# A change to a kernel

A Trainium2 kernel in raw Bass. Each change is traced through the code before it is run; then its result is given, and at the end why.

## The inputs

From the reference program:

~~~python
D_MODEL = 1024
BATCH = 1
SEQ = 512
DEPTH = 2
CHUNK = 64
Q_BLOCK = 128
N_MIXERS = 2
N_CONV_LAYERS = (DEPTH + 1) // 2
N_ATTN_LAYERS = DEPTH // 2
CONV_WIDTH = 31
N_HEADS = 8
HEAD_DIM = D_MODEL // N_HEADS // 2
V_DIM = 2 * HEAD_DIM
N_GROUPS = 4
EXPERTS_PER_GROUP = 8
N_EXPERTS = N_GROUPS * EXPERTS_PER_GROUP
TOP_K = 2
D_EXPERT = D_MODEL // 2
ROW_BLOCK = 256
EPS = 1e-6
kernel_name = "hybrid_conv_diffattn_hmoe"
_drawn_inputs = setup_inputs
def setup_inputs(seed: int = 0) -> dict:
    key = jax.random.key(seed)
    ks = iter(jax.random.split(key, 32))
    f32 = jnp.float32
    def nrm(shape, scale):
        return jax.random.normal(next(ks), shape, f32) * scale
    def gain(shape):
        return 1.0 + nrm(shape, 0.02)
    D, NC, NA = D_MODEL, N_CONV_LAYERS, N_ATTN_LAYERS
    return {
        "x": nrm((BATCH, SEQ, D), 1.0),
        "norm1_g": gain((DEPTH, D)),
        "norm2_g": gain((DEPTH, D)),
        "conv_w_in": nrm((NC, D, 2 * D), D ** -0.5),
        "conv_b_in": nrm((NC, 2 * D), 0.02),
        "conv_dw": nrm((NC, CONV_WIDTH, D), CONV_WIDTH ** -0.5),
        "conv_dw_b": nrm((NC, D), 0.02),
        "conv_ln_g": gain((NC, D)),
        "conv_ln_b": nrm((NC, D), 0.02),
        "conv_w_out": nrm((NC, D, D), D ** -0.5),
        "conv_b_out": nrm((NC, D), 0.02),
        "attn_w_qkv": nrm((NA, D, 3 * D), D ** -0.5),
        "attn_q_g": gain((NA, HEAD_DIM)),
        "attn_k_g": gain((NA, HEAD_DIM)),
        "attn_lq1": nrm((NA, HEAD_DIM), 0.1),
        "attn_lk1": nrm((NA, HEAD_DIM), 0.1),
        "attn_lq2": nrm((NA, HEAD_DIM), 0.1),
        "attn_lk2": nrm((NA, HEAD_DIM), 0.1),
        "attn_subln_g": gain((NA, V_DIM)),
        "attn_w_o": nrm((NA, D, D), D ** -0.5),
        "moe_w_grp": nrm((DEPTH, D, N_GROUPS), D ** -0.5),
        "moe_b_grp": nrm((DEPTH, N_GROUPS), 0.01),
        "moe_w_exp": nrm((DEPTH, D, N_EXPERTS), D ** -0.5),
        "moe_b_exp": nrm((DEPTH, N_EXPERTS), 0.01),
        "moe_w1": nrm((DEPTH, N_EXPERTS, D, D_EXPERT), D ** -0.5),
        "moe_w3": nrm((DEPTH, N_EXPERTS, D, D_EXPERT), D ** -0.5),
        "moe_w2": nrm((DEPTH, N_EXPERTS, D_EXPERT, D), D_EXPERT ** -0.5),
    }
def setup_inputs(seed=0):
    import zlib
    import numpy as np
    out = dict(_drawn_inputs(seed))
    spreads = {}
    factors = {'attn_q_g': 4.045,
     'attn_k_g': 3.078,
     'attn_lq1': 5.234,
     'attn_subln_g': 2.832,
     'moe_b_grp': 8.0,
     'moe_b_exp': 3.95}
    for name, (base, spread) in spreads.items():
        noise = np.random.default_rng([zlib.crc32(name.encode()), seed]).standard_normal(out[name].shape)
        drawn = base * np.exp(spread * noise) if base else spread * noise
        out[name] = __import__('jax').numpy.asarray(drawn.astype(out[name].dtype))
    for name, factor in factors.items():
        out[name] = (out[name] * factor).astype(out[name].dtype)
    return out
~~~

## The kernel

This version passes the check below. Parts that the changes do not touch are left out, as marked.

~~~python
import math
from contextlib import ExitStack
import concourse.bass as bass
from concourse import mybir
F32 = mybir.dt.float32
F16 = mybir.dt.float16
BF16 = mybir.dt.bfloat16
I32 = mybir.dt.int32
ALU = mybir.AluOpType
ACT = mybir.ActivationFunctionType
AX = mybir.AxisListType
P = 128
D = 1024
T = 512
NT = T // P
NC = D // P
EPS = 1e-6
TAPS = 31
# ... lines 19 to 25 left out
EXPERTS = GROUPS * PER_GROUP
D_EXPERT = 512
ROUTES = GROUPS + EXPERTS
SLOTS = 64
ASSIGN = 2 * T
OVER = (ASSIGN - 1) // (SLOTS + 1)
TILES = EXPERTS + OVER
STEPS = T // SLOTS - 1
# ... lines 34 to 40 stand in the diff
MOE_UNITS = 3 * (EXPERTS - 1)
FIRST = (0, MIX_UNITS[0] + MOE_UNITS)
ROUTE_LOADS = 16 * (12 + 6 * LAYERS)
LAMBDA_INIT = 0.8 - 0.6 * math.exp(-0.3 * 1)
def trunk(nc, x, norm1_g, norm2_g, conv_w_in, conv_b_in, conv_dw, conv_dw_b, conv_ln_g, conv_ln_b,
# ... lines 46 to 49 left out
    def sb(name, shape, dt=F32):
        return ctx.enter_context(nc.sbuf_tensor(name, shape, dt))
    def sem(name):
        return ctx.enter_context(nc.semaphore(name))
    with ctx:
        x_res = sb("x_res", [P, NT, D])
        hT = sb("hT", [P, NC, T])
        ring = sb("ring", [P, RING, UNIT])
        area1 = sb("area1", [P, UNIT])
        area2 = sb("area2", [P, UNIT])
        area3 = sb("area3", [P, UNIT])
        scratch = sb("scratch", [P, 5632])
        ident = sb("ident", [P, P])
        ones = sb("ones", [P, P])
        halves = sb("halves", [P, P])
        iota_slot = sb("iota_slot", [P, P])
        iota_tile = sb("iota_tile", [P, TILES])
# ... lines 67 to 74 stand in the diff
        ones16 = sb("ones16", [P, P], F16)
        before16 = sb("before16", [P, P], F16)
        norm_g = sb("norm_g", [P, 2 * LAYERS, NC])
        w_route = sb("w_route", [P, LAYERS, NC, ROUTES])
        b_route = sb("b_route", [1, LAYERS, ROUTES])
        chan = sb("chan", [P, NC, TAPS + 5])
        qk_g = sb("qk_g", [P, 2])
        sub_g = sb("sub_g", [P, 1])
        lam_in = sb("lam_in", [P, 4, HEAD_DIM])
        small = sb("small", [P, 64])
        gates = sb("gates", [P, 2, NT])
# ... lines 86 to 98 stand in the diff
        consts_ready, params_loaded, x_loaded = sem("consts_ready"), sem("params_loaded"), [sem(f"x_loaded{t}") for t in range(NT)]
        gain_loaded, route_loaded = sem("gain_loaded"), sem("route_loaded")
        unit_loaded = [sem(f"unit_loaded{i}") for i in range(RING)]
        extra_loaded = [sem(f"extra_loaded{k}") for k in range(3)]
        dve_chain, dve_taps = sem("dve_chain"), sem("dve_taps")
        act_chain = sem("act_chain")
        pool_chain = sem("pool_chain")
        ssq_done, std_done, xn_done = sem("ssq_done"), sem("std_done"), sem("xn_done")
        rstd_done = sem("rstd_done")
        xt_ready, xt_taken = sem("xt_ready"), sem("xt_taken")
        x_done = sem("x_done")
        chan_ready, chan_taken = sem("chan_ready"), sem("chan_taken")
        glu_ready, gate_done, u_done = sem("glu_ready"), sem("gate_done"), sem("u_done")
        tap_made, tap_added, conv_done, sq_done = sem("tap_made"), sem("tap_added"), sem("conv_done"), sem("sq_done")
        stats_ready, ln_var, ln_std, ln_x, ln_done = sem("stats_ready"), sem("ln_var"), sem("ln_std"), sem("ln_x"), sem("ln_done")
        mix_ready = sem("mix_ready")
        xn_stored, logits_ready, exp_in, exp_done = sem("xn_stored"), sem("logits_ready"), sem("exp_in"), sem("exp_done")
        picks_done, ranks_ready, hot_done, lists_ready, lists_done = (
            sem("picks_done"), sem("ranks_ready"), sem("hot_done"), sem("lists_ready"), sem("lists_done"))
        qk_ready, qk_sq, qk_ss, qk_root, qk_rec, qk_rs_ready, qk_scaled, qk_done = (
            sem("qk_ready"), sem("qk_sq"), sem("qk_ss"), sem("qk_root"), sem("qk_rec"), sem("qk_rs_ready"),
            sem("qk_scaled"), sem("qk_done"))
        v_ready, v_done = sem("v_ready"), sem("v_done")
        s_ready, m_done, p_done, a_done = sem("s_ready"), sem("m_done"), sem("p_done"), sem("a_done")
        aT_ready, aT_done, o_ready, o_done, o_sq = sem("aT_ready"), sem("aT_done"), sem("o_ready"), sem("o_done"), sem("o_sq")
        on_std, on_done, oT_ready, oT_done = sem("on_std"), sem("on_done"), sem("oT_ready"), sem("oT_done")
        lam_sum, lam_exp = sem("lam_sum"), sem("lam_exp")
        names = ("xT_ready", "xT_taken", "up_ready", "silu_done", "h_done", "hid_ready", "hid_taken", "y_ready", "y_taken")
# ... lines 127 to 133 stand in the diff
        over_w2 = [sem(f"over_w2{l}") for l in range(LAYERS)]
        at_copied = [sem(f"at_copied{l}") for l in range(LAYERS)]
# ... lines 136 to 142 stand in the diff
        block = ctx.enter_context(nc.Block())
        def unit(n):
            return ring[:, n % RING, :]
# ... lines 146 to 160 left out
        PAD = TAPS - 1
        u_buf = [scratch[:, b * (T + PAD):(b + 1) * (T + PAD)] for b in range(2)]
        base = 2 * (T + PAD)
# ... lines 164 to 175 left out
        y_sb = [scratch[:, 4608 + s * 512:5120 + s * 512] for s in range(2)]
        extra_units = (area3[:], hT[:].rearrange("p c t -> p (c t)"), area1[:])
        ahead_unit = area2[:]
        r2 = lambda a, n: scratch[:, 3264 + a:3264 + a + n]
# ... lines 180 to 186 left out
        both = r2(768, 64).bitcast(F16).rearrange("p (t e) -> p t e", t=NT)
# ... lines 188 to 192 left out
        cmp = r2(1152, EXPERTS * STEPS)
        g_eq = r2(1376, NT * GROUPS).rearrange("p (t g) -> p t g", t=NT)
        g_cand = r2(1392, NT * GROUPS).rearrange("p (t g) -> p t g", t=NT)
        g_dif = r2(1408, NT * GROUPS).rearrange("p (t g) -> p t g", t=NT)
        g_exp = r2(1424, NT * GROUPS).rearrange("p (t g) -> p t g", t=NT)
        v4 = lambda k: r2(1440 + NT * k, NT)
# ... lines 199 to 211 stand in the diff
        oh = [r.rearrange("p (b f) -> p b f", b=NT) for r in ring3[6:8]]
        oT = area2[:].rearrange("p (h t) -> p h t", h=HEADS)
        qk_sqb = [area1[:, c * T:(c + 1) * T] for c in range(2)]
        qk_rs_wide = [area1[:, (4 + c) * T:(5 + c) * T] for c in range(2)]
        qk_g_sb = [area1[:, (2 + c) * T:(3 + c) * T] for c in range(2)]
        p_sb = [scratch[:, b * 1024:(b + 1) * 1024].rearrange("p (c k) -> p c k", c=2) for b in range(3)]
# ... lines 218 to 245 left out
        N_PRE = (0, 2)
        N_MOE = (1, 3)
        @block.sync
        def _(sp):
            def load_unit(dst, halves, done):
                for h in range(2):
                    sp.dma_start(dst[h], halves[h]).then_inc(done, 16)
# ... lines 253 to 258 left out
            def moe_weights(l, freed, meanwhile):
# ... lines 260 to 265 left out
                def load_expert(e, ring_place, freed, count=3):
                    for k, src in enumerate(expert_units(e)[:count]):
                        n = n0 + 3 * ring_place + k
                        sp.wait_ge(*freed[k])
# ... lines 270 to 275 left out
                for k, src in enumerate(expert_units(EXTRA)):
                    sp.wait_ge(*extra_free[k])
                    load_unit(flat_halves(extra_units[k]), src, extra_loaded[k])
                n = n0 + 3 * EXTRA + 2
                sp.wait_ge(xe_loaded[l][1], 16)
# ... lines 281 to 287 left out
                sp.wait_ge(lists_done, l + 1)
                n_over = sp.value_load(ctl[0:1, 0:1], min_val=0, max_val=OVER)
                def over_tile(j, freed=None):
                    e = sp.value_load(ctl[0:1, bass.ds(j + 1, 1)], min_val=0, max_val=EXPERTS - 1)
                    for k, w in enumerate(expert_units(e)):
                        if freed:
                            sp.wait_ge(*freed[k])
# ... lines 295 to 298 left out
                with sp.If(n_over > 1):
                    with sp.Fori(1, n_over) as j:
                        sp.wait_ge(over[l]["y_ready"], j)
# ... lines 302 to 304 left out
            for t in range(NT):
                sp.dma_start(x_res[:, t, :], x[0, t * P:(t + 1) * P, :]).then_inc(x_loaded[t], 16)
                if t == 0:
                    sp.dma_start(norm_g[:, 0, :], norm1_g[0].rearrange("(h p j) -> p h j", h=2, j=4)).then_inc(gain_loaded, 16)
            mix_unit(0, cols_dram(w_in, 0))
            mix_unit(1, cols_dram(w_in, D))
            sp.dma_start(chan_rows[0:TAPS, :], conv_dw[0]).then_inc(params_loaded, 16)
            for r, vec in enumerate((conv_dw_b, conv_ln_g, conv_ln_b)):
                sp.dma_start(chan_rows[TAPS + r:TAPS + r + 1, :], vec).then_inc(params_loaded, 16)
            sp.dma_start(chan_rows[TAPS + 3:TAPS + 5, :], conv_b_in[0].rearrange("(r n) -> r n", r=2)).then_inc(params_loaded, 16)
            sp.dma_start(b_out, conv_b_out).then_inc(params_loaded, 16)
# ... lines 316 to 319 left out
            for n, g in ((1, norm2_g[0]), (2, norm1_g[1]), (3, norm2_g[1])):
                sp.dma_start(norm_g[:, n, :], g.rearrange("(h p j) -> p h j", h=2, j=4)).then_inc(route_loaded, 16)
            for s, (lo, vec) in enumerate(((0, attn_q_g), (64, attn_q_g), (0, attn_k_g), (64, attn_k_g))):
                sp.dma_start(qk_g[lo:lo + 64, s // 2:s // 2 + 1], vec[0].rearrange("(p o) -> p o", o=1)).then_inc(route_loaded, 16)
            sp.dma_start(sub_g[:], attn_subln_g[0].rearrange("(p o) -> p o", o=1)).then_inc(route_loaded, 16)
            for s, vec in enumerate((attn_lq1, attn_lk1, attn_lq2, attn_lk2)):
                sp.dma_start(lam_in[:, s, :], vec.to_broadcast([P, HEAD_DIM])).then_inc(route_loaded, 16)
            for l in range(LAYERS):
                for h in range(2):
                    rows = lambda w: w[l].rearrange("(h p j) n -> p h j n", h=2, j=4)[:, h]
                    sp.dma_start(w_route[:, l, 4 * h:4 * h + 4, 0:GROUPS], rows(moe_w_grp)).then_inc(route_loaded, 16)
                    sp.dma_start(w_route[:, l, 4 * h:4 * h + 4, GROUPS:ROUTES], rows(moe_w_exp)).then_inc(route_loaded, 16)
                sp.dma_start(b_route[:, l, 0:GROUPS], moe_b_grp[l:l + 1, :]).then_inc(route_loaded, 16)
                sp.dma_start(b_route[:, l, GROUPS:ROUTES], moe_b_exp[l:l + 1, :]).then_inc(route_loaded, 16)
            n0 = FIRST[1]
            w_qkv, w_o = attn_w_qkv[0], attn_w_o[0]
            qkv_cols = (0, D, 2 * D, 512, D + 512, 2 * D + 512)
            done = main[0]
            def qkv_unit(n):
                if n >= 3:
                    sp.wait_ge(done["up_ready" if n < 5 else "y_ready"], EXPERTS)
                mix_unit(n0 + n, cols_dram(w_qkv, qkv_cols[n]))
# ... lines 342 to 348 stand in the diff
            for n in range(2):
# ... lines 350 to 358 stand in the diff
            g = nc.gpsimd
            linked = [0]
            def link(ins):
                linked[0] += 1
                ins.then_inc(pool_chain, 1)
# ... lines 364 to 371 stand in the diff
            link(g.memset(halves[0:64, 0:64], 1.0))
            link(g.memset(halves[0:64, 64:P], 0.0))
# ... lines 374 to 376 left out
                link(g.memset(u_buf[b][:, 0:PAD], 0.0))
            link(g.iota(iota_slot[:].rearrange("p (a s) -> p a s", a=2), [[0, 2], [1, SLOTS]], base=0, channel_multiplier=0, allow_small_or_imprecise_dtypes=True))
# ... lines 379 to 385 stand in the diff
            link(g.memset(ones16[:], 1.0))
            link(g.affine_select(out=before16[:], in_=ones16[:], compare_op=ALU.is_gt, fill=0.0, base=0,
                                 pattern=[[1, P]], channel_multiplier=-1))
            g.memset(step_count[:], 0.0).then_inc(consts_ready, 1)
            k = 0
            for ct in range(NC):
                for w in range(1, POOL_TAPS):
# ... lines 393 to 396 left out
                    g.tensor_tensor(pacc[ct % 2], pacc[ct % 2], tap[(k - 1) % TAP_BUFS], ALU.add).then_inc(tap_added, 1)
            def moe_rows(l):
                m, o = main[l], over[l]
                def gather(s, e, wait_at):
                    g.tensor_copy(at_in[:, s:s + 1], rows_in[:, bass.ds(e, 1)]).then_inc(at_copied[l], 1)
                    pool.wait_ge(at_copied[l], wait_at)
                    alone(pool)
# ... lines 404 to 420 stand in the diff
                pool.wait_ge(xn_stored, 16 * NT * (l + 1))
                for s in range(2):
                    gather(s, s, s + 1)
                def next_rows(e, s, wait_at):
# ... lines 425 to 431 stand in the diff
                next_rows(EXPERTS - 1, 1, 2 * EXPERTS - 4)
                scatter(0, EXPERTS - 4, 2 * EXPERTS - 3)
                def over_gather(j):
                    g.tensor_copy(at_in[:, 0:1], rows_in[:, bass.ds(j + EXPERTS, 1)]).then_inc(at_copied_over[l], 1)
                    pool.wait_ge(at_copied_over[l], j * 2 + 1)
                    alone(pool)
                    g.indirect_dma_start(out=xe[0], out_offset=None, in_=xn_dram[l][:, :],
# ... lines 439 to 452 stand in the diff
                    pool.wait_ge(m["xT_ready"], EXPERTS - 1)
                    over_gather(0)
# ... lines 455 to 461 stand in the diff
                        over_gather(j)
                        over_scatter(j)
                g.memset(step_count[:, 0:1], 0.0).then_inc(moe_over, 1)
# ... lines 465 to 467 left out
        def _(act):
            a = nc.scalar
            linked = [0]
            def link(ins):
                linked[0] += 1
                ins.then_inc(act_chain, 1)
# ... lines 474 to 483 stand in the diff
                act.wait_ge(rstd_done, 4 * n + t + 1)
                a.activation(xn[:, t, :], x_res[:, t, :], ACT.Copy, scale=rstd[:, t:t + 1]).then_inc(xn_done, 1)
            for t in range(NT):
                norm_stats(N_PRE[0], t)
                normalise(N_PRE[0], t)
# ... lines 489 to 497 left out
            for ct in range(NC):
# ... lines 499 to 501 left out
                for w in range(POOL_TAPS):
# ... lines 503 to 506 left out
                    a.activation(dst, u_buf[ct % 2][:, w:w + T], ACT.Copy, scale=chan[:, ct, w:w + 1]).then_inc(tap_made, 1)
# ... lines 508 to 514 left out
            for ct in range(NC):
                act.wait_ge(ln_x, ct + 1)
                a.activation(uT[:, ct, :], uT[:, ct, :], ACT.Silu, bias=chan[:, ct, TAPS + 2:TAPS + 3],
                             scale=chan[:, ct, TAPS + 1:TAPS + 2]).then_inc(ln_done, 1)
            def route(l):
                n = N_MOE[l]
                for t in range(NT):
                    norm_stats(n, t)
                    normalise(n, t)
# ... lines 524 to 529 stand in the diff
                a.activation(v4(4), v4(3), ACT.Exp).then_inc(exp_done, 1)
# ... lines 531 to 569 stand in the diff
            for t in range(NT):
                norm_stats(N_PRE[1], t)
                normalise(N_PRE[1], t)
            act.wait_ge(lam_sum, 1)
            a.activation(lam_t[:, 2:4], lam_t[:, 0:2], ACT.Exp).then_inc(lam_exp, 1)
            def qk_square(h, c):
# ... lines 576 to 579 left out
                a.activation(qk_g_sb[c], qk_bank[c][:], ACT.Copy, scale=qk_g[:, c:c + 1]).then_inc(qk_scaled, 1)
            def take_v(h):
# ... lines 582 to 584 left out
                a.activation(vh[h % 2].rearrange("p b f -> p (b f)"), v_bank[:], ACT.Copy).then_inc(v_done, 1)
# ... lines 586 to 601 left out
            def take_aT(i):
# ... lines 603 to 606 left out
                a.activation(aT[i % 2][:, 0:P * (b + 1)], aT_bank[:, 0:P * (b + 1)], ACT.Copy).then_inc(aT_done, 1)
            for h, g, e in attention_steps():
# ... lines 609 to 628 left out
                if e is not None:
                    act.wait_ge(o_sq, NT * (e + 1))
                    cols = slice(NT * e, NT * (e + 1))
                    a.activation(o_std[:, cols], o_ssq[:, cols], ACT.Sqrt, bias=eps[:], scale=1.0 / P).then_inc(on_std, 1)
                if h is not None:
                    act.wait_ge(qk_ss, 2 * (h + 1))
                    a.activation(qk_std, ss_bank, ACT.Sqrt, bias=eps[:], scale=1.0 / HEAD_DIM).then_inc(qk_root, 1)
            route(1)
            act.wait_ge(lists_done, 2)
            experts(1)
        @block.vector
        def _(dve):
            v = nc.vector
            linked = [0]
            def link(ins):
                linked[0] += 1
                ins.then_inc(dve_chain, 1)
                dve.wait_ge(dve_chain, linked[0])
            def invert_rms(n, t):
                dve.wait_ge(std_done, 4 * n + t + 1)
                v.reciprocal(rstd[:, t:t + 1], std[:, t:t + 1]).then_inc(rstd_done, 1)
            def take_hT(n, t):
                for h in range(2):
                    dve.wait_ge(xt_ready, 8 * n + 2 * t + h + 1)
                    v.tensor_tensor(hT[:, 4 * h:4 * h + 4, t * P:(t + 1) * P],
                                    bank[6 + h][:].rearrange("p (j t) -> p j t", j=4),
                                    norm_g[:, n, 4 * h:4 * h + 4].unsqueeze(2).to_broadcast([P, 4, P]),
                                    ALU.mult).then_inc(xt_taken, 1)
# ... lines 657 to 667 left out
            def gated(ct):
# ... lines 669 to 672 left out
                v.scalar_tensor_tensor(ub[:, PAD:PAD + T], bank[2 * (ct % 2)][:], chan[:, ct, TAPS + 3:TAPS + 4], sg[ct % 2],
                                       ALU.add, ALU.mult).then_inc(u_done, 1)
            gated(0)
            for ct in range(NC):
# ... lines 677 to 679 left out
                for k, w in enumerate(range(POOL_TAPS, TAPS)):
# ... lines 681 to 686 left out
                    if k < 2:
                        ins = v.tensor_scalar(acc, ub[:, w:w + T], chan[:, ct, w:w + 1],
                                              chan[:, ct, TAPS:TAPS + 1] if k == 0 else 0.0, ALU.mult, ALU.add)
                    else:
                        ins = v.scalar_tensor_tensor(dst, ub[:, w:w + T], chan[:, ct, w:w + 1], acc, ALU.mult, ALU.add)
                    ins.then_inc(dve_taps, 1)
# ... lines 693 to 699 left out
                v.tensor_tensor(uT[:, ct, :], uT[:, ct, :], last, ALU.add).then_inc(conv_done, 1)
# ... lines 701 to 707 left out
            for ct in range(NC):
                link(v.tensor_tensor(uT[:, ct, :], uT[:, ct, :], ln_mu, ALU.subtract))
                v.tensor_tensor(uT[:, ct, :], uT[:, ct, :], ln_r, ALU.mult).then_inc(ln_x, 1)
            def add_mix(l):
                for t in range(NT):
                    for n in range(2):
# ... lines 714 to 716 left out
                        ins = v.tensor_tensor(xs, xs, mix_bank(l, 2 * t + n)[:], ALU.add)
# ... lines 718 to 721 left out
                        else:
                            ins.then_inc(x_done, 1)
                    invert_rms(N_MOE[l], t)
                take_hT(N_MOE[l], NT - 1)
            def route(l):
                bt = lambda ap, k: ap.unsqueeze(2).to_broadcast([P, ap.shape[1], k])
# ... lines 728 to 755 left out
                v.tensor_tensor(both, pick[0], pick[1], ALU.add).then_inc(picks_done, 1)
# ... lines 757 to 774 left out
                link(v.tensor_reduce(v8(3), cmp_a, AX.X, ALU.add))
                link(v.scalar_tensor_tensor(v8(4), v8(3), -float(SLOTS), v8(1), ALU.mult, ALU.add))
                link(v.tensor_scalar(v8(0), v8(0), 99.0, None, ALU.add))
                link(v.scalar_tensor_tensor(v8(5), v8(3), float(EXPERTS - 1), v8(2), ALU.add, ALU.add))
                link(v.tensor_tensor(v8(5), v8(5), v8(0), ALU.subtract))
                link(v.scalar_tensor_tensor(v8(5), v8(3), 0.0, v8(5), ALU.is_gt, ALU.mult))
# ... lines 781 to 787 stand in the diff
                link(v.tensor_reduce(over_e[0:1, 1:OVER + 1], oc, AX.X, ALU.add))
                link(v.tensor_copy(over_e[0:1, 0:1], tiles_inc[0:1, EXPERTS - 1:EXPERTS]))
                link(v.tensor_scalar(ctl[:], over_e[0:1, :], float(EXPERTS), None, ALU.min))
                dve.wait_ge(exp_done, 2 * l + 1)
                link(v.tensor_reduce(v4(6), g_exp, AX.X, ALU.add))
                dve.wait_ge(exp_done, 2 * l + 2)
                link(v.tensor_scalar(v4(7), v4(4), 1.0, None, ALU.add))
# ... lines 795 to 807 stand in the diff
                v.tensor_tensor(xeT[s].rearrange("p j h k -> p (j h) k"),
                                bank[s][:].rearrange("p (c k) -> p c k", k=SLOTS),
                                gain_jh[n], ALU.mult).then_inc(sems["xT_taken"], 1)
            def hidden(sems, s, e1):
                dve.wait_ge(sems["silu_done"], e1)
                v.tensor_tensor(h_sb[s], s_sb[s][SLOTS:P, :], bank[2 + s][SLOTS:P, :], ALU.mult).then_inc(sems["h_done"], 1)
            def take_hid(sems, s, e1):
                dve.wait_ge(sems["hid_ready"], e1)
                v.tensor_copy(hidT[s].rearrange("p j k -> p (j k)"), bank[4 + s][:, 0:256]).then_inc(sems["hid_taken"], 1)
# ... lines 817 to 821 left out
            def experts(l):
# ... lines 823 to 837 left out
                with dve.If(n_over > 0):
                    with dve.Fori(0, n_over) as j:
# ... lines 840 to 858 stand in the diff
                                   norm_g[:, 2 * l + 1, :].rearrange("p (h j) -> p j h", h=2)))
# ... lines 860 to 867 stand in the diff
            for c in range(2):
                link(v.tensor_tensor(lam_in[:, 2 * c, :], lam_in[:, 2 * c, :], lam_in[:, 2 * c + 1, :], ALU.mult))
                ins = v.tensor_reduce(lam_t[:, c:c + 1], lam_in[:, 2 * c, :], AX.X, ALU.add)
                if c == 0:
                    link(ins)
                else:
                    ins.then_inc(lam_sum, 1)
# ... lines 875 to 881 left out
            def combine(i):
# ... lines 883 to 889 left out
                v.scalar_tensor_tensor(a_sb[i % 2][:, 0:W], p_sb[i % 3][:, 1, 0:W], r1c[:, i:i + 1],
                                       p_sb[i % 3][:, 0, 0:W], ALU.mult, ALU.add).then_inc(a_done, 1)
            def take_o(i):
                h, b = pairs[i]
                dve.wait_ge(o_ready, i + 1)
                v.tensor_scalar(oh[h % 2][:, b, :], o_bank[:, 0:P], o_r[:, i:i + 1], None, ALU.mult).then_inc(o_done, 1)
            def norm_qk(h, c):
                dve.wait_ge(qk_rs_ready, 2 * h + c + 1)
                v.tensor_tensor((qT, kT)[c][h % 2], qk_g_sb[c], rs_bank[c][:], ALU.mult).then_inc(qk_done, 1)
            for h, g, e in attention_steps():
# ... lines 900 to 919 left out
                if e is not None:
# ... lines 921 to 923 left out
                    v.tensor_tensor(oh[e % 2], oh[e % 2], o_rn[:, cols].unsqueeze(2).to_broadcast([P, NT, P]),
                                    ALU.mult).then_inc(on_done, 1)
# ... lines 926 to 931 left out
                if e is not None:
                    dve.wait_ge(oT_ready, e + 1)
                    v.tensor_scalar(oT[:, e, :], aT_bank[:], sub_g[:], None, ALU.mult).then_inc(oT_done, 1)
# ... lines 935 to 938 left out
        def _(pe):
            mm = nc.tensor.matmul
# ... lines 941 to 986 left out
            def mix_out(l, n0, src, bias):
                for n in range(2):
                    loaded(pe, n0 + n)
                for t in range(NT):
                    for n in range(2):
# ... lines 992 to 998 stand in the diff
                            last = mm(dst[:], src[:, c, t * P:(t + 1) * P], w_chunks(n0 + n)[:, c, :],
                                      start=c == 0, stop=c == NC - 1 and not bias)
                        if bias:
                            last = mm(dst[:], ones[0:1, :], b_out[:, n * 512:(n + 1) * 512], start=False, stop=True)
# ... lines 1003 to 1019 left out
            def route(l):
                pe.wait_ge(picks_done, l + 1)
                for t in range(NT):
                    for u in range(t + 1):
                        mm(bank[4][:, t * EXPERTS:(t + 1) * EXPERTS], ones16[:] if u < t else before16[:], both[:, u, :],
                           start=u == 0, stop=u == t)
# ... lines 1026 to 1035 stand in the diff
                    last = nc.tensor.transpose(bank[s][:, j * P:(j + 1) * P], xe[s][:, j:j + 509:4], ident[:])
                last.then_inc(sems["xT_ready"], 1)
            def up(sems, s, w1, w3, e1):
                pe.wait_ge(sems["xT_taken"], e1)
# ... lines 1040 to 1047 left out
            def hid_T(sems, s, e1):
                pe.wait_ge(sems["h_done"], e1)
# ... lines 1050 to 1053 left out
                last.then_inc(sems["hid_ready"], 1)
            def down(sems, s, w2, e1):
                pe.wait_ge(sems["hid_taken"], e1)
# ... lines 1057 to 1062 left out
            def experts(l):
# ... lines 1064 to 1073 left out
                def down_step(e, s, weights, first=False):
                    w2, *w2_loaded = weights[2]
                    pe.wait_ge(*w2_loaded)
                    if not first:
                        pe.wait_ge(m["y_taken"], e - 1)
# ... lines 1079 to 1116 left out
                        hid_T(o, 0, j + 1)
                        pe.wait_ge(over_w2[l], j * 32 + 32)
                        down(o, 0, unit(n1 + 2), j + 1).then_inc(o["y_ready"], 1)
# ... lines 1120 to 1125 stand in the diff
            n0 = FIRST[1]
            pe.wait_ge(xt_taken, 8 * (N_PRE[1] + 1))
            def qk_half(h, c, half):
# ... lines 1129 to 1268 left out
                    output_T(e)
                if h is not None:
                    v_half(h, 1)
# ... lines 1272 to 1277 stand in the diff
        "attn_subln_g", "attn_w_o", "moe_w_grp", "moe_b_grp", "moe_w_exp", "moe_b_exp", "moe_w1", "moe_w3", "moe_w2"]
def kernel(**inputs):
    import numpy as np
# ... lines 1281 to 1291 left out
~~~

## The check

Each version is built for the chip and then run in the instruction-level simulator with its race detector on. The run must end, and the outputs must be finite and agree with the reference within bounds. A version can fail by a data race, a semaphore race, a deadlock, NaN or inf, wrong values, a read of memory that it has not written, or a refusal by the build. The simulator fills memory that was never written with NaN and refuses most reads of bytes that still belong to an earlier tile.

## Change 1, to the kernel above

~~~diff
--- before.py
+++ after.py
@@ -34,7 +34,7 @@
 RING = 6
 UNIT = 4096
 BIG = 3.0e38
-FAR = 1.0e6
+FAR = 2048.0
 LAYERS = 2
 MIX_UNITS = (6, 8)
 EXTRA = 2
@@ -67,8 +67,9 @@
         iota_exp = sb("iota_exp", [P, EXPERTS])
         steps = sb("steps", [P, STEPS])
         step_count = sb("step_count", [P, 2 * NT])
-        assign1 = sb("assign1", [P, 2, NT])
-        half_m2 = sb("half_m2", [P, 1])
+        token2 = sb("token2", [P, 2, NT])
+        far_half = sb("far_half", [P, 1])
+        spare_row = sb("spare_row", [P, 1])
         eps = sb("eps", [P, 1])
         mask_row = sb("mask_row", [1, P], BF16)
         mask_col = sb("mask_col", [1, CHUNK], BF16)
@@ -86,13 +87,13 @@
         gain_sb = sb("gain_sb", [P, LAYERS, NC])
         ctl = sb("ctl", [1, 1 + OVER], I32)
         rows_in = sb("rows_in", [P, TILES], I32)
-        rows_out = sb("rows_out", [P, TILES], I32)
+        gate_list = sb("gate_list", [P, TILES])
         at_in = sb("at_in", [P, 2], I32)
         at_out = sb("at_out", [P, 2], I32)
         banks2 = [ctx.enter_context(nc.psum_tensor(f"banks{2 * i}_{2 * i + 1}", [P, 2, 512], F32)) for i in range(4)]
         bank = [banks2[i // 2][:, i % 2, :] for i in range(8)]
         xn_dram = [nc.dram_tensor(f"xn_dram{l}", [2 * T, D // 2], F32, kind="Internal").ap() for l in range(LAYERS)]
-        y_dram = [nc.dram_tensor(f"y_dram{l}", [2 * ASSIGN, D // 2], F32, kind="Internal").ap() for l in range(LAYERS)]
+        sum_dram = [nc.dram_tensor(f"sum_dram{l}", [2 * T + P, D // 2], F32, kind="Internal").ap() for l in range(LAYERS)]
         def small_at(a, n=1):
             return small[:, a:a + n]
         ssq, std, rstd = small_at(0, NT), small_at(4, NT), small_at(8, NT)
@@ -127,7 +128,10 @@
         main = [{n: sem(f"{n}_main{l}") for n in names} for l in range(LAYERS)]
         over = [{n: sem(f"{n}_over{l}") for n in names} for l in range(LAYERS)]
         xe_loaded = [[sem(f"xe_loaded{l}_{s}") for s in range(2)] for l in range(LAYERS)]
-        y_stored = [[sem(f"y_stored{l}_{s}") for s in range(2)] for l in range(LAYERS)]
+        y_added = [sem(f"y_added{l}") for l in range(LAYERS)]
+        x_saved = [sem(f"x_saved{l}") for l in range(LAYERS)]
+        gates_listed = sem("gates_listed")
+        gates_ready = sem("gates_ready")
         over_xe = [sem(f"over_xe{l}") for l in range(LAYERS)]
         over_y = [sem(f"over_y{l}") for l in range(LAYERS)]
         over_w = [sem(f"over_w{l}") for l in range(LAYERS)]
@@ -136,7 +140,7 @@
         at_copied_over = [sem(f"at_copied_over{l}") for l in range(LAYERS)]
         moe_over = sem("moe_over")
         waits_alone = sem("waits_alone")
-        y_loaded = [sem(f"y_loaded{t}") for t in range(NT)]
+        sum_loaded = [sem(f"sum_loaded{t}") for t in range(NT)]
         out_stored = sem("out_stored")
         def alone(eng):
             eng.sem_inc(waits_alone, 1)
@@ -199,13 +203,9 @@
         v8 = lambda k: r2(1504 + 2 * NT * k, 2 * NT)
         over_cmp = r2(1600, OVER * EXPERTS)
         over_e = r2(2080, OVER + 1)
-        list_f = r2(2100, TILES)
-        list_pad = r2(2150, TILES)
-        list_i = r2(2200, TILES).bitcast(I32)
-        list_j = r2(2250, TILES).bitcast(I32)
-        hot_slot = scratch[:, 2048:2048 + NT * P].bitcast(F16).rearrange("p (k s) -> p k s", k=2 * NT)
-        hot_tile = scratch[:, 3072:3072 + NT * TILES].bitcast(F16).rearrange("p (k s) -> p k s", k=2 * NT)
-        y_in = [(area1, area2)[t // 2][:, (t % 2) * 2048:(t % 2 + 1) * 2048] for t in range(NT)]
+        hot_slot = scratch[:, 1280:1280 + 2 * NT * P].rearrange("p (k s) -> p k s", k=2 * NT)
+        hot_token = scratch[:, 2304:2304 + 2 * NT * TILES].rearrange("p (k s) -> p k s", k=2 * NT)
+        hot_tile = scratch[:, 2680:2680 + 2 * NT * TILES].rearrange("p (k s) -> p k s", k=2 * NT)
         ring3 = [area3[:, b * T:(b + 1) * T] for b in range(8)]
         qT, kT = ring3[0:2], ring3[2:4]
         vh = [r.rearrange("p (b f) -> p b f", b=NT) for r in ring3[4:6]]
@@ -342,7 +342,7 @@
             moe_weights(0, [(glu_ready, 4)] * 2 + [(glu_ready, 8)] * 2 + [(mix_ready, 8)] * 2, lambda: qkv_unit(3))
             sp.wait_ge(moe_over, 1)
             for t in range(NT):
-                sp.wait_ge(y_loaded[t], 16)
+                sp.wait_ge(sum_loaded[t], 16)
             for n in (0, 1, 2, 4, 5):
                 qkv_unit(n)
             sp.wait_ge(qk_ready, 8)
@@ -350,9 +350,11 @@
                 mix_unit(n0 + 6 + n, rows_dram(w_o, n * 512))
             moe_weights(1, [(v_ready, 4), (qk_ready, 15), (qk_ready, 16), (v_ready, 8)] + [(mix_ready, 16)] * 2,
                         lambda: None)
+            sp.wait_ge(y_added[1], 16 * EXPERTS)
+            sp.wait_ge(moe_over, 2)
             for t in range(NT):
-                sp.wait_ge(x_done, 12 + t + 1)
-                sp.dma_start(out[0, t * P:(t + 1) * P, :], x_res[:, t, :]).then_inc(out_stored, 16)
+                sp.dma_start(out[0, t * P:(t + 1) * P, :].rearrange("p (h f) -> (p h) f", h=2),
+                             sum_dram[1][2 * t * P:2 * (t + 1) * P, :]).then_inc(out_stored, 16)
             sp.wait_ge(out_stored, 16 * NT)
         @block.gpsimd
         def _(pool):
@@ -364,8 +366,9 @@
                 pool.wait_ge(pool_chain, linked[0])
             link(g.memset(ones[:], 1.0))
             link(g.memset(eps[:], EPS))
-            link(g.memset(half_m2[0:SLOTS], -2.0))
-            link(g.memset(half_m2[SLOTS:P], -1.0))
+            link(g.memset(far_half[0:SLOTS], FAR))
+            link(g.memset(far_half[SLOTS:P], FAR + 1.0))
+            link(g.iota(spare_row[:], [[1, 1]], base=2 * T, channel_multiplier=1, allow_small_or_imprecise_dtypes=True))
             link(g.memset(mask_row[:, 0:CHUNK], 1.0))
             link(g.memset(mask_row[:, CHUNK:P], 0.0))
             link(g.memset(mask_col[:], -1.0e30))
@@ -379,7 +382,7 @@
             link(g.iota(iota_tile[:], [[1, TILES]], base=0, channel_multiplier=0, allow_small_or_imprecise_dtypes=True))
             link(g.iota(iota_exp[:], [[1, EXPERTS]], base=-99, channel_multiplier=0, allow_small_or_imprecise_dtypes=True))
             link(g.iota(steps[:], [[SLOTS, STEPS]], base=SLOTS, channel_multiplier=0, allow_small_or_imprecise_dtypes=True))
-            link(g.iota(assign1[:], [[1, 2], [2 * P, NT]], base=1, channel_multiplier=2, allow_small_or_imprecise_dtypes=True))
+            link(g.iota(token2[:], [[0, 2], [2 * P, NT]], base=-int(FAR), channel_multiplier=2, allow_small_or_imprecise_dtypes=True))
             link(g.memset(ident[:], 0.0))
             link(g.affine_select(out=ident[:], in_=ident[:], compare_op=ALU.not_equal, fill=1.0, base=0,
                                  pattern=[[-1, P]], channel_multiplier=1))
@@ -404,17 +407,19 @@
                     g.indirect_dma_start(out=xe[s], out_offset=None, in_=xn_dram[l][:, :],
                                          in_offset=bass.IndirectOffsetOnAxis(ap=at_in[:, s:s + 1], axis=0),
                                          bounds_check=2 * T - 1, oob_is_err=False).then_inc(xe_loaded[l][s], 16)
-                def scatter(s, e, wait_at):
+                def scatter(s, e, wait_at, first=False):
                     pool.wait_ge(m["y_taken"], e + 1)
                     alone(pool)
-                    g.tensor_copy(at_out[:, s:s + 1], rows_out[:, bass.ds(e, 1)]).then_inc(at_copied[l], 1)
+                    g.tensor_copy(at_out[:, s:s + 1], rows_in[:, bass.ds(e, 1)]).then_inc(at_copied[l], 1)
                     pool.wait_ge(at_copied[l], wait_at)
+                    if not first:
+                        pool.wait_ge(y_added[l], e * 16)
                     alone(pool)
-                    g.indirect_dma_start(out=y_dram[l][:, :],
+                    g.indirect_dma_start(out=sum_dram[l][:, :],
                                          out_offset=bass.IndirectOffsetOnAxis(ap=at_out[:, s:s + 1], axis=0),
-                                         in_=y_sb[s], in_offset=None,
-                                         bounds_check=2 * ASSIGN - 1, oob_is_err=False).then_inc(y_stored[l][s], 16)
-                pool.wait_ge(x_done, 8 * l + 4)
+                                         in_=y_sb[s], in_offset=None, compute_op=ALU.add,
+                                         bounds_check=2 * T + P - 1, oob_is_err=True).then_inc(y_added[l], 16)
+                pool.wait_ge(x_done, 4 * (l + 1))
                 for s in range(2):
                     link(g.memset(xe[s], 0.0))
                 pool.wait_ge(lists_done, l + 1)
@@ -425,7 +430,11 @@
                     pool.wait_ge(m["xT_ready"], e - 1)
                     gather(s, e, wait_at)
                 next_rows(2, 0, 3)
-                with pool.Fori(0, EXPERTS // 2 - 2) as i:
+                pool.wait_ge(x_saved[l], 16 * (NT + 1))
+                for s in range(2):
+                    next_rows(s + 3, 1 - s, 2 * s + 4)
+                    scatter(s, s, 2 * s + 5, first=s == 0)
+                with pool.Fori(1, EXPERTS // 2 - 2) as i:
                     for s in range(2):
                         next_rows(i * 2 + (s + 3), 1 - s, i * 4 + (2 * s + 4))
                         scatter(s, i * 2 + s, i * 4 + (2 * s + 5))
@@ -439,14 +448,14 @@
                                          in_offset=bass.IndirectOffsetOnAxis(ap=at_in[:, 0:1], axis=0),
                                          bounds_check=2 * T - 1, oob_is_err=False).then_inc(over_xe[l], 16)
                 def over_scatter(j):
-                    g.tensor_copy(at_out[:, 0:1], rows_out[:, bass.ds(j + EXPERTS, 1)]).then_inc(at_copied_over[l], 1)
+                    g.tensor_copy(at_out[:, 0:1], rows_in[:, bass.ds(j + EXPERTS, 1)]).then_inc(at_copied_over[l], 1)
                     pool.wait_ge(at_copied_over[l], j * 2 + 2)
                     pool.wait_ge(o["y_taken"], j + 1)
                     alone(pool)
-                    g.indirect_dma_start(out=y_dram[l][:, :],
+                    g.indirect_dma_start(out=sum_dram[l][:, :],
                                          out_offset=bass.IndirectOffsetOnAxis(ap=at_out[:, 0:1], axis=0),
-                                         in_=y_sb[0], in_offset=None,
-                                         bounds_check=2 * ASSIGN - 1, oob_is_err=False).then_inc(over_y[l], 16)
+                                         in_=y_sb[0], in_offset=None, compute_op=ALU.add,
+                                         bounds_check=2 * T + P - 1, oob_is_err=True).then_inc(over_y[l], 16)
                     pool.wait_ge(over_y[l], j * 16 + 16)
                 n_over = pool.value_load(ctl[0:1, 0:1], min_val=0, max_val=OVER)
                 with pool.If(n_over > 0):
@@ -455,7 +464,7 @@
                 for e in range(EXPERTS - 3, EXPERTS):
                     scatter(e % 2, e, EXPERTS + e + 1)
                 with pool.If(n_over > 0):
-                    pool.wait_ge(y_stored[l][0], 16 * (EXPERTS // 2))
+                    pool.wait_ge(y_added[l], 16 * EXPERTS)
                     over_scatter(0)
                 with pool.If(n_over > 1):
                     with pool.Fori(1, n_over) as j:
@@ -474,10 +483,12 @@
                 act.wait_ge(act_chain, linked[0])
             act.wait_ge(consts_ready, 1)
             def norm_stats(n, t):
-                if n == 0:
+                if n == N_PRE[0]:
                     act.wait_ge(x_loaded[t], 16)
+                elif n == N_PRE[1]:
+                    act.wait_ge(sum_loaded[t], 16)
                 else:
-                    act.wait_ge(x_done, 4 * (n - 1) + t + 1)
+                    act.wait_ge(x_done, 2 * (n - 1) + t + 1)
                 link(a.activation(junk, x_res[:, t, :], ACT.Square, accum_out=ssq[:, t:t + 1]))
                 a.activation(std[:, t:t + 1], ssq[:, t:t + 1], ACT.Sqrt, bias=eps[:], scale=1.0 / D).then_inc(std_done, 1)
             def normalise(n, t):
@@ -524,6 +535,9 @@
                     act.wait_ge(xn_done, 4 * n + t + 1)
                     act.dma_start(xn_dram[l][2 * t * P:2 * (t + 1) * P, :].rearrange("(p h) f -> p h f", h=2),
                                   xn[:, t, :].rearrange("p (h f) -> p h f", h=2)).then_inc(xn_stored, 16)
+                    act.dma_start(sum_dram[l][2 * t * P:2 * (t + 1) * P, :].rearrange("(p h) f -> p h f", h=2),
+                                  x_res[:, t, :].rearrange("p (h f) -> p h f", h=2)).then_inc(x_saved[l], 16)
+                act.dma_start(sum_dram[l][2 * T:2 * T + P, :], x_res[:, 0, 0:D // 2]).then_inc(x_saved[l], 16)
                 act.wait_ge(exp_in, 2 * l + 1)
                 a.activation(g_exp, g_dif, ACT.Exp).then_inc(exp_done, 1)
                 act.wait_ge(exp_in, 2 * l + 2)
@@ -531,39 +545,41 @@
             def silu_of(sems, s, e1):
                 act.wait_ge(sems["up_ready"], e1)
                 a.activation(s_sb[s][SLOTS:P, :], bank[2 + s][0:SLOTS, :], ACT.Silu).then_inc(sems["silu_done"], 1)
-            def take_y(sems, s, e1):
+            def take_y(sems, s, e1, at):
                 act.wait_ge(sems["y_ready"], e1)
-                a.activation(y_sb[s], bank[6 + s][:], ACT.Copy).then_inc(sems["y_taken"], 1)
+                a.activation(y_sb[s], bank[6 + s][:], ACT.Copy, scale=gate_list[:, bass.ds(at, 1)]).then_inc(sems["y_taken"], 1)
             def experts(l):
                 m = main[l]
                 def step(e, s, first=False):
                     silu_of(m, s, e + 1)
                     if not first:
-                        act.wait_ge(y_stored[l][1 - s], e * 8 - (16 - 8 * s))
-                    take_y(m, 1 - s, e)
+                        act.wait_ge(y_added[l], e * 16 - 32)
+                    take_y(m, 1 - s, e, e - 1)
                 silu_of(m, 0, 1)
+                act.wait_ge(gates_listed, l + 1)
                 step(1, 1, first=True)
                 step(2, 0, first=True)
                 with act.Fori(0, EXPERTS // 2 - 2) as i:
                     for q in range(2):
                         step(i * 2 + (3 + q), 1 - q)
-                act.wait_ge(y_stored[l][0], 8 * EXPERTS - 16)
-                take_y(m, 0, EXPERTS - 1)
+                act.wait_ge(y_added[l], 16 * EXPERTS - 48)
+                take_y(m, 0, EXPERTS - 1, EXPERTS - 2)
                 silu_of(m, 1, EXPERTS)
-                act.wait_ge(y_stored[l][1], 8 * EXPERTS - 16)
-                take_y(m, 1, EXPERTS)
+                act.wait_ge(y_added[l], 16 * EXPERTS - 32)
+                take_y(m, 1, EXPERTS, EXPERTS - 1)
                 n_over = act.value_load(ctl[0:1, 0:1], min_val=0, max_val=OVER)
                 with act.If(n_over > 0):
-                    act.wait_ge(y_stored[l][0], 16 * (EXPERTS // 2))
+                    act.wait_ge(y_added[l], 16 * EXPERTS)
                     with act.Fori(0, n_over) as j:
                         silu_of(over[l], 0, j + 1)
-                        take_y(over[l], 0, j + 1)
-                for s in range(2):
-                    act.wait_ge(y_stored[l][s], 16 * (EXPERTS // 2))
-                act.wait_ge(moe_over, l + 1)
-                for t in range(NT):
-                    act.dma_start(y_in[t], y_dram[l][4 * t * P:4 * (t + 1) * P, :].rearrange("(p r) f -> p (r f)", r=4)
-                                  ).then_inc(y_loaded[t], 16)
+                        take_y(over[l], 0, j + 1, j + EXPERTS)
+                if l + 1 < LAYERS:
+                    act.wait_ge(y_added[l], 16 * EXPERTS)
+                    act.wait_ge(moe_over, l + 1)
+                    for t in range(NT):
+                        act.dma_start(x_res[:, t, :].rearrange("p (h f) -> p h f", h=2),
+                                      sum_dram[l][2 * t * P:2 * (t + 1) * P, :].rearrange("(p h) f -> p h f", h=2)
+                                      ).then_inc(sum_loaded[t], 16)
             route(0)
             act.wait_ge(lists_done, 1)
             experts(0)
@@ -781,7 +797,7 @@
                 link(v.tensor_tensor(v8(5), v8(5), v8(0), ALU.add))
                 link(v.tensor_tensor(hot_slot, iota_slot[:].unsqueeze(1).to_broadcast([P, 2 * NT, P]), bt(v8(4), P), ALU.is_equal))
                 link(v.tensor_tensor(hot_tile, iota_tile[:].unsqueeze(1).to_broadcast([P, 2 * NT, TILES]), bt(v8(5), TILES), ALU.is_equal))
-                v.tensor_tensor(hot_tile, hot_tile, bt(assign1[:].rearrange("p k t -> p (k t)"), TILES), ALU.mult).then_inc(hot_done, 1)
+                v.tensor_tensor(hot_token, hot_tile, bt(token2[:].rearrange("p k t -> p (k t)"), TILES), ALU.mult).then_inc(hot_done, 1)
                 oc = over_cmp[0:1, :].rearrange("p (j e) -> p j e", e=EXPERTS)
                 link(v.tensor_tensor(oc, tiles_inc[0:1, :].unsqueeze(1).to_broadcast([1, OVER, EXPERTS]),
                                      iota_tile[0:1, 0:OVER].unsqueeze(2).to_broadcast([1, OVER, EXPERTS]), ALU.is_le))
@@ -795,13 +811,12 @@
                 link(v.tensor_tensor(v4(6), v4(6), v4(7), ALU.mult))
                 link(v.reciprocal(gates[:, 0, :], v4(6)))
                 link(v.tensor_tensor(gates[:, 1, :], gates[:, 0, :], v4(4), ALU.mult))
+                dve.wait_ge(hot_done, 2 * l + 1)
+                v.tensor_tensor(hot_tile, hot_tile, bt(gates[:].rearrange("p k t -> p (k t)"), TILES), ALU.mult).then_inc(hot_done, 1)
                 dve.wait_ge(lists_ready, l + 1)
-                link(v.tensor_scalar(list_pad, bank[4][:, 256:256 + TILES], 0.0, FAR, ALU.is_equal, ALU.mult))
-                link(v.tensor_scalar(list_f, bank[4][:, 256:256 + TILES], 2.0, half_m2[:], ALU.mult, ALU.add))
-                link(v.tensor_tensor(rows_out[:], list_f, list_pad, ALU.add))
-                link(v.tensor_scalar(list_i, rows_out[:], 1, 0x7FFFFFFE, ALU.logical_shift_right, ALU.bitwise_and))
-                link(v.tensor_scalar(list_j, rows_out[:], 1, None, ALU.bitwise_and))
-                v.tensor_tensor(rows_in[:], list_i, list_j, ALU.bitwise_or).then_inc(lists_done, 1)
+                v.tensor_scalar(rows_in[:], bank[4][:, 256:256 + TILES], far_half[:], spare_row[:], ALU.add, ALU.min).then_inc(lists_done, 1)
+                dve.wait_ge(gates_ready, l + 1)
+                v.tensor_copy(gate_list[:], bank[4][:, 256 + TILES:256 + 2 * TILES]).then_inc(gates_listed, 1)
             def take_xT(l, sems, s, e1):
                 n = N_MOE[l]
                 dve.wait_ge(sems["xT_ready"], e1)
@@ -840,19 +855,6 @@
                         take_xT(l, over[l], 0, j + 1)
                         hidden(over[l], 0, j + 1)
                         take_hid(over[l], 0, j + 1)
-                for t in range(NT):
-                    dve.wait_ge(y_loaded[t], 16 * (l + 1))
-                    for k in range(2):
-                        ins = v.scalar_tensor_tensor(x_res[:, t, :], y_in[t][:, k * D:(k + 1) * D], gates[:, k, t:t + 1],
-                                                     x_res[:, t, :], ALU.mult, ALU.add)
-                        if k == 0:
-                            link(ins)
-                            if l + 1 < LAYERS and t >= 1:
-                                invert_rms(N_PRE[l + 1], t - 1)
-                        else:
-                            ins.then_inc(x_done, 1)
-                    if l + 1 < LAYERS and t >= 2:
-                        take_hT(N_PRE[l + 1], t - 2)
             dve.wait_ge(route_loaded, ROUTE_LOADS)
             for l in range(LAYERS):
                 link(v.tensor_copy(gain_sb[:, l, :].rearrange("p (j h) -> p j h", h=2),
@@ -860,8 +862,10 @@
             add_mix(0)
             route(0)
             experts(0)
-            invert_rms(N_PRE[1], NT - 1)
-            take_hT(N_PRE[1], NT - 2)
+            for t in range(NT):
+                invert_rms(N_PRE[1], t)
+                if t >= 1:
+                    take_hT(N_PRE[1], t - 1)
             take_hT(N_PRE[1], NT - 1)
             link(v.tensor_scalar(qk_g[:, 0:1], qk_g[:, 0:1], HEAD_DIM ** -0.5, None, ALU.mult))
             link(v.tensor_scalar(sub_g[:], sub_g[:], 1.0 - LAMBDA_INIT, None, ALU.mult))
@@ -992,7 +996,7 @@
                         k = 8 * l + 2 * t + n
                         dst = mix_bank(l, 2 * t + n)
                         if t >= 2:
-                            pe.wait_ge(x_done, 8 * l + t - 1)
+                            pe.wait_ge(x_done, 4 * l + t - 1)
                         for c in range(NC - 1 if 2 * t + n < ahead[l] else 0, NC):
                             if t == 0 and n == 0:
                                 pe.wait_ge((ln_done, oT_done)[l], c + 1)
@@ -1026,10 +1030,15 @@
                 for u in range(NT):
                     last = mm(bank[4][:, P:P + EXPERTS], ones16[:], both[:, u, :], start=u == 0, stop=u == NT - 1)
                 last.then_inc(ranks_ready, 1)
-                pe.wait_ge(hot_done, l + 1)
+                pe.wait_ge(hot_done, 2 * l + 1)
                 for a in range(2 * NT):
-                    last = mm(bank[4][:, 256:256 + TILES], hot_slot[:, a, :], hot_tile[:, a, :], start=a == 0, stop=a == 2 * NT - 1)
+                    last = mm(bank[4][:, 256:256 + TILES], hot_slot[:, a, :], hot_token[:, a, :], start=a == 0, stop=a == 2 * NT - 1)
                 last.then_inc(lists_ready, 1)
+                pe.wait_ge(hot_done, 2 * l + 2)
+                for a in range(2 * NT):
+                    last = mm(bank[4][:, 256 + TILES:256 + 2 * TILES], hot_slot[:, a, :], hot_tile[:, a, :],
+                              start=a == 0, stop=a == 2 * NT - 1)
+                last.then_inc(gates_ready, 1)
                 stay_warm(4, bank[7])
             def rows_T(sems, s):
                 for j in range(4):
@@ -1120,6 +1129,7 @@
             mix_out(0, 4, uT, True)
             route(0)
             pe.wait_ge(lists_done, 1)
+            pe.wait_ge(gates_listed, 1)
             experts(0)
             for t in range(NT):
                 transpose_xn(N_PRE[1], t)
@@ -1272,6 +1282,7 @@
             mix_out(1, n0 + 6, oT, False)
             route(1)
             pe.wait_ge(lists_done, 2)
+            pe.wait_ge(gates_listed, 2)
             experts(1)
 _INS = ["x", "norm1_g", "norm2_g", "conv_w_in", "conv_b_in", "conv_dw", "conv_dw_b", "conv_ln_g", "conv_ln_b",
         "conv_w_out", "conv_b_out", "attn_w_qkv", "attn_q_g", "attn_k_g", "attn_lq1", "attn_lk1", "attn_lq2", "attn_lk2",
~~~

### Trace

1. Hunks, in order.
 - Constants: `FAR` becomes 2048.
 - SBUF: `assign1`, `half_m2` become `token2`, `far_half`, `spare_row`; `rows_out` becomes `gate_list`.
 - DRAM: `y_dram` becomes `sum_dram` [1152, 512].
 - Semaphores: `y_stored` becomes `y_added`, `x_saved`; `gates_listed`, `gates_ready` are new; `y_loaded` becomes `sum_loaded`.
 - Scratch: `hot_slot`, `hot_token`, `hot_tile` are F32 at 1280, 2304, 2680; `y_in` goes.
 - SP: waits on `sum_loaded`; output copied from `sum_dram[1]`.
 - Pool: new constants; scatters accumulate.
 - ACT: `x_saved` stores, gate scale in `take_y`, `x_res` reload.
 - DVE: lists in one instruction, gates multiplied into `hot_tile`; combine loop removed; N_PRE[1] loop re-timed.
 - PE: `x_done` count changed; a second group of matmuls in `bank[4]`; waits on `gates_listed`.

2. List values. OVER = 1023 // 65 = 15, so TILES = 47. `token2` is 2*token - 2048, from -2048 to -1026. A filled slot gives 2*token after adding 2048, or 2*token + 1 on the upper partitions. An empty slot gives 2048 or 2049, and the `min` with `spare_row` = 1024 + p gives 1024 + p. Real rows end at 1023, so `min` leaves them alone. The maximum is 1151 = `2 * T + P - 1`, within the scatter bound; the gather skips rows above 1023. Both pointer scalars are F32, which meets the one-dtype rule.

3. Could one accumulating DMA name a row twice? Token rows of one tile are distinct, and its spare rows differ by partition. The two halves have opposite parity for tokens. No duplicates arise.

4. Are accumulates ordered with one another and with the initial store? The first scatter follows `pool.wait_ge(x_saved[l], 16 * (NT + 1))` = 80, which matches four tile stores plus the spare-row store. Each later scatter has `pool.wait_ge(y_added[l], e * 16)`: 16 for e=1, 224 for e=14, 496 for e=31. Overflow scatters follow 512 and then their own `over_y`. This chain closes the read-modify-write hazard that the Trainium skill's DMA page describes.

5. `at_copied` counts. Gathers 0 and 1 give 1, 2; `next_rows(2, 0, 3)` gives 3; the peeled pair waits for 4, 5, 6, 7. The loop from i=1 begins at 8, and i=13 ends at 59. Then 60, 61, and the last three scatters 62, 63, 64. All agree.

6. `y_sb` reuse. `step(e, s)` writes the result of expert e-1 and needs scatter e-3 finished, so 16*(e-2) = `e * 16 - 32`. For e=3 this is 16. The tail needs 29*16 = 464 = 512 - 48 and 30*16 = 480 = 512 - 32. The `at_out` column of scatter e-2 is free by the same wait through `y_taken`.

7. `x_done` after the removed combine loop. Only `add_mix` increments it, 4 per layer. ACT waits `2 * (n - 1) + t + 1`: 1..4 for n=1, 5..8 for n=3. PE waits 4l + t - 1 and Pool 4(l+1). For n=2 the wait moves to `sum_loaded[t]`, issued after `y_added` 512 and `moe_over`. The reload of `x_res` cannot overtake the `x_saved` reads, since Pool passed `x_saved` first.

8. `gate_list` is first read after `act.wait_ge(gates_listed, l + 1)`, with DVE's copy as writer. `scale=gate_list[:, bass.ds(at, 1)]` is a [P, 1] operand per partition, which ACTIVATE takes; the skill does not say whether its address may be register-held.

9. Scratch. `hot_slot` spans 1280..2303, `hot_token` 2304..2679, `hot_tile` 2680..3055, below `r2` at 3264. Pool may gather into `xe` after `lists_done`, while PE still reads `hot_slot`. The placement of `xe` is in left-out lines, so no finding rests on it.

10. `hot_tile` in place. DVE waits `hot_done` 2l+1 before overwriting, and PE reads `hot_tile` only after 2l+2. The k, t order of `gates` matches `token2`. That operand is ordered.

11. Now `bank[4]`. PE writes columns 256..302, increments `lists_ready`, and next waits only `pe.wait_ge(hot_done, 2 * l + 2)`. DVE issues that increment on the gate multiply, then `dve.wait_ge(lists_ready, l + 1)`, then reads `bank[4][:, 256:256 + TILES]`. Question: what holds PE's second group, columns 303..349 of the same bank, until that read ends? `lists_done` is waited on by PE only after `route(0)` returns, and `gates_listed` likewise. `stay_warm` comes after the second group. Nothing printed between the two groups waits on the read.

12. On timing, layer 0: after the first `hot_done`, PE runs eight 47-column matmuls while DVE does the overflow and gate chain. `lists_ready` is then very likely already met when DVE signals the second `hot_done`. The read by DVE and the eight gate matmuls by PE start together, on all 128 partitions of one bank. Columns are disjoint, but the skill's PSUM page states that a TensorE write and a VectorE read in one bank and quadrant collide whichever columns they touch. The removed code had no second group, so its list read met an idle bank.

13. Does `start` of the second group damage the list values? It clears written-bits of the bank, not data, and the first group is finished. Values themselves survive apart from the collision. The later `gate_list` read waits `gates_ready`, so it is ordered.

14. SP's output waits `y_added[1]` = 512 and `moe_over` = 2, after every overflow scatter. That copy is ordered.

15. Weighing. The arithmetic, accumulate chain and buffer counts hold. The unordered pair is DVE's `rows_in` read against PE's gate group in `bank[4]`, met first in layer 0's route. If the detector judged PSUM only by address, the disjoint columns would let it through; by bank it is a conflict. The forecast is a data race.

Verdict before the run: it fails with a data race (chance of passing: 36 in 100).

### Result

The version failed with a data race.

~~~text
PsumBankConflict: PSUM bank conflict (core 0): DVE READ(banks4_5) and the earlier PE WRITE(banks4_5) both use PSUM bank 4, partitions 0-31, and nothing orders them: the earlier instruction is PE instruction #354 and engine DVE is only synchronized with PE instructions through #346.
Prior Instruction I-4236 :  PE Matmult out=[dt.float32@banks4_5_set+303:[[1024, 128], [1, 47]]] in=[dt.float32@scratch_set+3009:[[5632, 128], [1, 47]], dt.float32@scratch_set+2176:[[5632, 128], [1, 128]]] start_tensor_calc=False stop_tensor_calc=True tile_size=(128, 128) tile_position=(0, 0)  update:S[gates_ready]++1
Current Instruction I-2964 : DVE TensorScalarPtr wait:S[lists_ready]>=1 out=[dt.int32@rows_in_set:[[47, 128], [1, 47]]] in=[dt.float32@banks4_5_set+256:[[1024, 128], [1, 47]], dt.float32@far_half_set:[[1, 128], [1, 1]], dt.float32@spare_row_set:[[1, 128], [1, 1]]] op0=AluOpType.add reverse0=False op1=AluOpType.min reverse1=False apply_transpose=False is_tensor_scalar_addr=False is_scalar_tensor_tensor=False is_tensor_tensor_scan=False negate_second_output=False  update:S[lists_done]++1
~~~

## Trying a fix

Steps 11 and 12 found this. PE #354 (`banks4_5_set+303`, I-4236) ends the gate group; DVE's I-2964 reads `banks4_5_set+256` and knows PE only through #346, eight matmuls earlier. PE must wait for that read's own `lists_done` before the group.

~~~diff
--- before.py
+++ after.py
@@ -1036,4 +1036,5 @@
                 last.then_inc(lists_ready, 1)
                 pe.wait_ge(hot_done, 2 * l + 2)
+                pe.wait_ge(lists_done, l + 1)
                 for a in range(2 * NT):
                     last = mm(bank[4][:, 256 + TILES:256 + 2 * TILES], hot_slot[:, a, :], hot_tile[:, a, :],
~~~

`lists_done` rises when the `rows_in` read completes, so the gate group starts on an idle bank in both layers. DVE signals `hot_done` 2l+2 and then needs only `lists_ready`, already behind PE, so no cycle forms. The later read waits for `gates_ready`, and PE waits for `gates_listed`. Pool may now gather during the group; `xe` likely lies clear of the `hot_` regions, since Pool clears it unordered with them. Later phases are still untested. Chance of passing: 83 in 100.

The patched version passed the check.

The run confirms that the added wait cures the conflict in both layers; the patched version was not run on a chip. It gives up the overlap of the gate group with the list read; a separate bank could keep it, if one is free there, which the printed lines do not show. The forecast's "Pool may now gather during the group" is no new risk: step 9 already had it. Its "`xe` likely lies clear" guessed at left-out lines; the check found no race there.

## Why change 1 failed

The rule is the one on the Trainium skill's PSUM page: TensorE and VectorE must not touch one bank and quadrant at once, even at disjoint columns. Before the change no second group followed, and `pe.wait_ge(lists_done, 1)`, or 2 in layer 1, held the experts back. A chip would be harmed where the two overlap: the page reports a collision error and wrong data in colliding reads (not run here).

The trace in hindsight. Step 11 decided it: its "Nothing printed between the two groups waits on the read" is what the message bears out. Step 12 supplied the rule on disjoint columns. Its "start together" is a timing guess; the message shows only that nothing orders the pair.

The result settles step 15's doubt: the check judges by bank, not by address alone. The patched version keeps the register-held `scale` operand of step 8, so the build accepts it. It also keeps the `xe` placement of step 9, which rests on left-out lines, and the check found no race there. Neither says anything about a chip.

To carry over. When a change adds an access by one engine to a PSUM bank and 32-partition quadrant that another engine also reads or writes, check that a wait orders the two, even when the columns are disjoint. Here that means a second matmul group and the read of the first group's result. A semaphore the reader raises before its read does not order it.
